# A change to a kernel

A Trainium2 kernel in Tile. Each change is traced through the code before it is run; then its result is given, and at the end why.

## The inputs

From the reference program:

~~~python
D_MODEL = 1024
BATCH = 1
SEQ = 256
DEPTH = 4
N_MIXERS = 4
N_S5 = (DEPTH + 3) // 4
N_GLA = (DEPTH + 2) // 4
N_DIFF = (DEPTH + 1) // 4
N_SSD = DEPTH // 4
EXPAND = 2
D_INNER = EXPAND * D_MODEL
EPS = 1e-6
MEM_LEN = 256
X_HEADS = 4
X_HEAD_DIM = 128
D_X = X_HEADS * X_HEAD_DIM
D_GATE = D_INNER + D_X
S5_GROUP = 16
S5_GROUPS = D_INNER // S5_GROUP
S5_STATE = 64
S5_CHUNK = 64
GLA_HEADS = 4
GLA_DK = D_MODEL // 2 // GLA_HEADS
GLA_DV = D_INNER // GLA_HEADS
GLA_RANK = 16
GLA_TAU = 16.0
GLA_CHUNK = 32
DIFF_HEADS = 16
DIFF_HALF = D_INNER // DIFF_HEADS // 2
DIFF_VDIM = 2 * DIFF_HALF
Q_BLOCK = 128
ROPE_THETA = 10000.0
MAX_POS_OFFSET = 4096
SSD_HEAD_DIM = 64
SSD_HEADS = D_INNER // SSD_HEAD_DIM
SSD_GROUPS = 8
SSD_HPG = SSD_HEADS // SSD_GROUPS
SSD_STATE = 128
SSD_CONV = 4
SSD_CONV_CH = D_INNER + 2 * SSD_GROUPS * SSD_STATE
SSD_CHUNK = 64
S5_IN = D_INNER + D_GATE + D_X
GLA_IN = 2 * GLA_HEADS * GLA_DK + D_INNER + GLA_RANK + D_GATE + D_X
F32 = jnp.float32
~~~

The reference program's inputs, by name, type and shape:

~~~text
x: float32 [1, 256, 1024]
mem: float32 [1, 256, 1024]
positions: int32 [1, 256]
norm_g: float32 [4, 1024]
w_out: float32 [4, 2560, 1024]
mem_norm_g: float32 [1024]
w_mem_kv: float32 [4, 1024, 1024]
xq_g: float32 [4, 128]
xk_g: float32 [4, 128]
s5_w_in: float32 [1, 1024, 5120]
s5_lam_re: float32 [1, 128, 64]
s5_lam_im: float32 [1, 128, 64]
s5_log_step: float32 [1, 128]
s5_b_re: float32 [1, 128, 64, 16]
s5_b_im: float32 [1, 128, 64, 16]
s5_c_re: float32 [1, 128, 16, 64]
s5_c_im: float32 [1, 128, 16, 64]
s5_d: float32 [1, 2048]
s5_w_glu: float32 [1, 2048, 2048]
gla_w_in: float32 [1, 1024, 6160]
gla_w_gk2: float32 [1, 16, 512]
gla_b_gk2: float32 [1, 512]
gla_norm_g: float32 [1, 512]
diff_w_in: float32 [1, 1024, 9216]
diff_q_g: float32 [1, 64]
diff_k_g: float32 [1, 64]
diff_lq1: float32 [1, 64]
diff_lk1: float32 [1, 64]
diff_lq2: float32 [1, 64]
diff_lk2: float32 [1, 64]
diff_subln_g: float32 [1, 128]
ssd_w_in: float32 [1, 1024, 7200]
ssd_conv_w: float32 [1, 4, 4096]
ssd_conv_b: float32 [1, 4096]
ssd_dt_bias: float32 [1, 32]
ssd_a_log: float32 [1, 32]
ssd_d: float32 [1, 32]
ssd_norm_g: float32 [1, 2048]
~~~

## The kernel

This version passes the check below. Parts that the changes do not touch are left out, as marked.

~~~python
import math
from contextlib import ExitStack
from itertools import chain
import concourse.bass as bass
import concourse.tile as tile
from concourse import mybir
from concourse.masks import make_identity
F32 = mybir.dt.float32
F32R = mybir.dt.float32r
I32 = mybir.dt.int32
AF = mybir.ActivationFunctionType
ALU = mybir.AluOpType
AX = mybir.AxisListType
MUL, ADD, SUB = ALU.mult, ALU.add, ALU.subtract
P = 128
DM = 1024
DI = 2048
DX = 512
EPS = 1e-6
PI = 3.1415925
TWO_PI_1 = 6.28125
TWO_PI_2 = 0.0019350051879882812
TWO_PI_3 = 3.0199159819567e-07
MAGIC = 12582912.0
def bc(ap, axis, n):
    v = ap.unsqueeze(axis)
    s = list(v.shape)
    s[axis] = n
    return v.to_broadcast(s)
class Net:
    def __init__(self, ctx, tc, a):
        self.nc, self.tc, self.a, self.ctx = tc.nc, tc, a, ctx
        nc = self.nc
        E = ctx.enter_context
        self.const = E(tc.tile_pool(name="const", bufs=1))
        self.wp = E(tc.tile_pool(name="wp", bufs=1))
        self.bp = E(tc.tile_pool(name="base", bufs=1))
        self.smp = E(tc.tile_pool(name="sm", bufs=3))
        self.psp = E(tc.tile_pool(name="ps", bufs=1, space=bass.MemoryType.PSUM))
        self.n = 0
        self.fill, self.keep = [], 0
        self.plan, self.ready, self.loaded = [], {}, 0
        self.ident = self.const.tile([P, P], F32, name="ident")
        make_identity(nc, self.ident)
        self.mhalf = self.const.tile([P, 16], F32, name="mhalf")
# ... lines 46 to 48 left out
        self.norm_g, = self.gains("normg", [(a["norm_g"].rearrange("a b -> (a b)"), 32)], nc.gpsimd)
    def tick(self, n=1):
        while n and len(self.fill) > self.keep:
            if next(self.fill[0], self) is self:
                self.fill.pop(0)
            else:
                n -= 1
    def drain(self, left=0):
        while len(self.fill) > left:
            for _ in self.fill.pop(0):
                pass
    def name(self, s):
        self.n += 1
        return f"{s}_{self.n}"
    def t4(self, pool, tag, bufs=1, dt=F32):
        return pool.tile([P, 1024], dt, tag=tag, name=self.name(tag), bufs=bufs)
    def pool(self, name, side="left"):
        return self.tc.tile_pool(name=name, bufs=1, side=side, reuse_waits="tile")
    def hT_slot(self, dt=F32R):
        return self.t4(self.bp, "hT", 4, dt).rearrange("p (k t) -> p k t", k=4)
    def sm(self, n, tag, bufs=None):
        return self.smp.tile([P, n], F32, tag=tag, name=self.name(tag), **({} if bufs is None else {"bufs": bufs}))
    def ps(self):
        return self.psp.tile([P, 512], F32, tag="ps", name=self.name("ps"), bufs=3)
    def ps2(self):
        return self.psp.tile([P, 512], F32, tag="ps2", name=self.name("ps2"), bufs=1)
    def acc(self):
        return self.psp.tile([P, 2, 512], F32, tag="acc", name=self.name("acc"), bufs=2)
    def rstd(self, ss, n, cnt):
        nc = self.nc
        v = self.sm(n, f"rv{n}")
        nc.gpsimd.tensor_scalar(v, ss, 1.0 / cnt, EPS, MUL, ADD)
        r = self.sm(n, f"rr{n}")
        nc.gpsimd.tensor_tensor(r, v, self.mhalf[:, :n], ALU.pow)
        return r
    def split(self, src, hi, lo, scale=None):
        nc = self.nc
        if scale is None:
            nc.scalar.copy(hi, src)
            nc.vector.tensor_tensor(lo, src, hi.bitcast(F32), SUB)
        else:
            nc.scalar.activation(hi, src, AF.Copy, scale=scale)
            nc.vector.scalar_tensor_tensor(lo, src, scale, hi.bitcast(F32), MUL, SUB)
    def gains(self, name, parts, queue):
        nc = self.nc
        n = sum(r for _, r in parts)
        t = self.smp.tile([n, P], F32, name=f"{name}n", bufs=1)
# ... lines 96 to 102 left out
        g = self.const.tile([P, n], F32, name=name)
        nc.vector.tensor_copy(g, ps[:, :n])
        return [g[:, i:j] for i, j in out]
    def all_gains(self):
        a = self.a
        flat = lambda v: v.rearrange("a b -> (a b)")
        self.mem_g, self.s5_d, self.gla_b, self.ssd_g, self.gla_g, self.diff_g, xq, xk = self.gains("gains", [
            (a["mem_norm_g"], 8), (a["s5_d"][0], 16), (a["gla_b_gk2"][0], 4), (a["ssd_norm_g"][0], 16),
            (a["gla_norm_g"][0], 4), (a["diff_subln_g"][0], 1), (flat(a["xq_g"]), 4), (flat(a["xk_g"]), 4)], self.nc.sync)
        self.qsc = self.const.tile([P, 4], F32, name="qsc")
        self.nc.vector.scalar_tensor_tensor(self.qsc, xq, float(P) ** -0.5, xk, MUL, MUL)
    def norm_T(self, xt, g, slot, pool, whole=False):
# ... lines 115 to 140 left out
    def norm_x(self, x, i):
        return self.norm_T([x[:, 0, :], x[:, 1, :]], self.norm_g[:, 8 * i:8 * i + 8], self.hT_slot,
                           self.xp)
    def trans_split(self, src, slot, perm=False, gain=None):
        nc = self.nc
        hi, lo = slot(), slot()
        for kp in range(2):
            ps = (self.ps2() if kp else self.ps()).rearrange("p (k t) -> p k t", k=2)
            for kk in range(2):
                for t in range(2):
                    k = kp * 2 + kk
                    nc.tensor.transpose(ps[:, kk, t * P:(t + 1) * P], src[:, t, k * P:(k + 1) * P], self.ident)
            if gain is not None:
                for kk in range(2):
                    k = kp * 2 + kk
                    self.split(ps[:, kk, :], hi[:, k, :], lo[:, k, :], gain[:, k:k + 1])
            elif perm:
                self.split(ps.rearrange("p k (h s j) -> p (k h) s j", h=2, s=4),
                           *(v[:, kp * 2:kp * 2 + 2, :].rearrange("p k (h j s) -> p (k h) s j", h=2, s=4)
                             for v in (hi, lo)))
            else:
                self.split(ps, hi[:, kp * 2:kp * 2 + 2, :], lo[:, kp * 2:kp * 2 + 2, :])
        return [(hi[:, k, :], lo[:, k, :]) for k in range(4)]
    def weights(self, w, nk, c, exact=True):
        per = max(1, 1024 // c)
        out = []
        for k0 in range(0, nk, per):
            m = min(per, nk - k0)
            raw, hi, lo = (pool.tile([P, 1024], dt, tag=tag, name=self.name(tag), bufs=5 if tag == "raw" else 4) if pool else None
# ... lines 170 to 178 left out
    def open_split(self):
        self.wp2 = self.ctx.enter_context(self.pool("split", "right"))
    def mm3(self, out, s, m, start, stop):
        mm = self.nc.tensor.matmul
        if len(s) == 1:
            mm(out, s[0], m[0], start=start, stop=stop)
        else:
            mm(out, s[0], m[0], start=start, stop=False)
            mm(out, s[0], m[1], start=False, stop=False)
            mm(out, s[1], m[0], start=False, stop=stop)
    def enlist(self, blocks):
        n = len(self.plan)
        self.plan += blocks
        return n
    def block(self, n):
        self.ahead(n + 1)
        return self.ready.pop(n)
    def ahead(self, n):
        while self.loaded <= min(n, len(self.plan) - 1):
            self.ready[self.loaded] = self.weights(*self.plan[self.loaded])
            self.loaded += 1
    def linear(self, *args):
        for _ in self.linear_steps(*args):
            pass
# ... lines 203 to 221 left out
    def out_order(self):
        return [(r, cb) for cb in range(2) for r in (4, 0, 1, 2)] + [(3, 0), (3, 1)]
    def branches(self, moT, brT):
        return lambda r: moT if r == 4 else brT[4 * r:4 * r + 4]
    def out_proj(self, *args):
        for _ in self.out_steps(*args):
            pass
# ... lines 229 to 255 left out
    def open_mem(self):
        nc, a = self.nc, self.a
        self.xp = self.ctx.enter_context(self.pool("xattn", "right"))
        m = [self.t4(self.xp, "xv"), self.t4(self.xp, "xk")]
        for t in range(2):
            nc.scalar.dma_start(m[t], a["mem"][0, t * P:(t + 1) * P, :])
        self.mem = m
    def norm_mem(self):
        n = iter(range(4))
        slot = lambda: self.xp.tile([P, 4, 256], F32R, name=f"mem{next(n)}")
        self.memT = self.norm_T(self.mem, self.mem_g, slot, self.xp)
    def headnorm(self, src):
        nc = self.nc
        sq = self.t4(self.xp, "xt", 3)
        nc.scalar.activation(sq, src, AF.Square)
        ss = self.sm(8, "ss8")
        nc.vector.tensor_reduce(ss, sq.rearrange("p (h d) -> p h d", d=P), AX.X, ADD)
        r = self.rstd(ss, 8, P)
        v = src.rearrange("p (h d) -> p h d", d=P)
        nc.vector.tensor_tensor(v, v, bc(r, 2, P), MUL)
    def head_T(self, src, out, scale=None):
        nc = self.nc
        v = src.rearrange("p (t h d) -> p t h d", t=2, h=4)
# ... lines 279 to 288 left out
    def mem_kv(self, i):
        nc = self.nc
        k, v = self.t4(self.xp, "xt", 3), self.t4(self.xp, "xv")
        vv = [k, v]
        def evac(nb, acc, c):
            nc.scalar.copy(vv[nb].rearrange("p (t c) -> p t c", t=2), acc)
        self.linear(self.memT, self.a["w_mem_kv"][i], 0, 1024, evac)
        self.headnorm(k)
        kT = self.head_T(k, self.t4(self.xp, "xk").rearrange("p (h t) -> p h t", h=4))
        self.kv = kT, v.rearrange("p (t c) -> p t c", t=2)
    def xattn(self, i, qx, zx, perm=False):
        nc = self.nc
        kT, v = self.kv
        self.headnorm(qx)
        self.tick()
        qT = self.head_T(qx, self.t4(self.xp, "xt", 3).rearrange("p (h t) -> p h t", h=4), self.qsc[:, i:i + 1])
        mo = self.t4(self.xp, "xt", 3).rearrange("p (t c) -> p t c", t=2)
        zv = zx.rearrange("p (t c) -> p t c", t=2)
        def scores(t):
            rs = self.sm(4, "xrs")
            pr = (self.t4(self.xp, "xt", 3) if t else self.t4(self.xp, "pr")).rearrange("p (h m) -> p h m", h=4)
            sums = self.sm(4, "xsum")
            for hp in range(2):
                s = self.ps().rearrange("p (h m) -> p h m", h=2)
                for hh in range(2):
                    h = hp * 2 + hh
                    nc.tensor.matmul(s[:, hh, :], qT[:, h, t * P:(t + 1) * P], kT[:, h, :], start=True, stop=True)
                mx = self.sm(2, "xmx")
                nc.vector.tensor_reduce(mx, s, AX.X, ALU.max, negate=True)
                for hh in range(2):
                    h = hp * 2 + hh
                    nc.scalar.activation(pr[:, h, :], s[:, hh, :], AF.Exp, bias=mx[:, hh:hh + 1],
                                         accum_out=sums[:, h:h + 1])
            nc.vector.reciprocal(rs, sums)
            return pr, rs
        def output(t, pr, rs):
            pT = self.t4(self.xp, "pT").rearrange("p (h m q) -> p h m q", h=4, m=2)
            for hp in range(2):
                tp = self.ps().rearrange("p (h m q) -> p h m q", h=2, m=2)
                for hh in range(2):
                    for mh in range(2):
                        nc.tensor.transpose(tp[:, hh, mh, :], pr[:, hp * 2 + hh, mh * P:(mh + 1) * P], self.ident)
                (nc.scalar.copy if hp else nc.vector.tensor_copy)(pT[:, hp * 2:hp * 2 + 2], tp)
            self.tick()
            pv = self.ps()
            for h in range(4):
                for mh in range(2):
                    nc.tensor.matmul(pv[:, h * P:(h + 1) * P], pT[:, h, mh, :], v[:, mh, h * P:(h + 1) * P],
                                     start=mh == 0, stop=mh == 1)
            for h in range(4):
                sl = slice(h * P, (h + 1) * P)
                nc.vector.scalar_tensor_tensor(mo[:, t, sl], pv[:, sl], rs[:, h:h + 1], zv[:, t, sl], MUL, MUL)
        self.tick()
        s0 = scores(0)
        self.tick()
        s1 = scores(1)
        output(0, *s0)
        output(1, *s1)
        self.tick()
        slot = lambda: self.t4(self.bp, "xq", 2, F32R).rearrange("p (k t) -> p k t", k=4)
        return self.trans_split(mo, slot, perm)
    def silu_tanh(self, z, t):
        nc = self.nc
        nc.scalar.activation(t, z, AF.Tanh, scale=0.5)
        nc.vector.scalar_tensor_tensor(z, t, 1.0, z, ADD, MUL)
    def qx_zx(self, *args):
        out = []
        for _ in self.qx_zx_steps(out, *args):
            pass
        return out
    def qx_zx_steps(self, out, xT, w, col, silu=True):
        nc = self.nc
        v2 = lambda t: t.rearrange("p (t c) -> p t c", t=2)
        def evac(nb, acc, c):
            out.append(self.t4(self.bp, "xq", 2))
            if nb == 0 and silu:
                nc.scalar.activation(v2(out[0]), acc, AF.Silu)
            else:
                nc.scalar.copy(v2(out[-1]), acc)
        return self.linear_steps(xT, w, col, 2 * DX, evac)
    def branch_slot(self, p):
        n = iter(range(8))
        return lambda: (self.t4(p, "brT", 4, F32R).rearrange("p (k t) -> p k t", k=4) if next(n) < 4
                        else self.hT_slot())
    def linear2(self, *args):
        for _ in self.linear2_steps(*args):
            pass
    def linear2_steps(self, xT, w, col0, ncols, evac, psum=None):
        nk = len(xT)
        c = 2048 // nk
        n0 = self.enlist([(w[:, col0 + i * c:col0 + i * c + c], nk, c, len(xT[0]) == 2) for i in range(ncols // c)])
        def steps():
            for i in range(ncols // c):
                ws = self.block(n0 + i)
                for b in range(c // P):
                    f = i * c // P + b
                    if f % 2 == 0:
                        ps = (psum or self.ps)().rearrange("p (c t) -> p c t", c=2)
                    for k in range(nk):
                        self.mm3(ps[:, f % 2, :], tuple(v[:, b * P:(b + 1) * P] for v in ws[k]), xT[k], k == 0,
                                 k == nk - 1)
                    if f % 2:
                        evac(f // 2, ps)
                yield
        return steps()
    def s5_tables(self, p, tp):
        nc, a = self.nc, self.a
        t0, t1, t2 = (self.t4(tp, f"tab{n}") for n in range(3))
        nat = t0[0:64, 0:384].rearrange("p (n x) -> p n x", n=3)
        nc.scalar.dma_start(nat[:, 0, :], a["s5_lam_re"][0].rearrange("(g two) p -> g (two p)", two=2))
# ... lines 399 to 408 left out
        def T(nm):
            i = next(cnt)
            return t1[:, 64 * i:64 * i + 64]
# ... lines 412 to 414 left out
        V = nc.vector
# ... lines 416 to 425 left out
        pw = tp.tile([P, 2, 4, 64], F32, name="s5pw")
        pwc = tp.tile([P, 2, 4, 64], F32, name="s5pwc")
        pwb = tp.tile([P, 2, 4, 64], F32, name="s5pwb")
        lp = p.tile([P, 2, 8, 64], F32, name="s5lp")
# ... lines 430 to 438 left out
        V.reciprocal(den, den)
        V.tensor_scalar(nr, L1[0], 1.0, None, SUB)
        co = tp.tile([P, 2, 64], F32, name="s5co")
        V.tensor_tensor(u1, nr, lre, MUL)
# ... lines 443 to 446 left out
        V.tensor_tensor(u4, nr, lim, MUL)
        V.tensor_tensor(u3, u3, u4, SUB)
        V.tensor_tensor(co[:, 1, :], u3, den, MUL)
        tmp = t2.rearrange("p (n m g) -> p n m g", n=4, m=4)
        def cmul(o, x, y, m):
            t = [tmp[:, i, :m, :] if m else tmp[:, i, 0, :] for i in range(4)]
            V.tensor_tensor(t[0], x[0], y[0], MUL)
            V.tensor_tensor(t[1], x[1], y[1], MUL)
            V.tensor_tensor(o[0], t[0], t[1], SUB)
            V.tensor_tensor(t[2], x[0], y[1], MUL)
            V.tensor_tensor(t[3], x[1], y[0], MUL)
            V.tensor_tensor(o[1], t[2], t[3], ADD)
# ... lines 459 to 472 left out
        i32 = p.tile([P, 32], F32, name="i32")
# ... lines 474 to 477 left out
        for i, (t, n) in enumerate(((pwc, 4), (pwb, 4), (lp[:, :, 0:1, :], 16))):
            t2 = p.tile([P, 2, t.shape[2], 64 // n, 2, n], F32, name=f"s5tw{i}")
            for c in range(2):
                v = t[:, c].rearrange("p e (k g) -> p (e k) g", g=n)
                V.tensor_copy(t2[:, c].rearrange("p e k c g -> p (e k) c g"), bc(v, 2, 2))
            twice.append(t2)
        return i32, lp, *twice
    def s5_unit(self, ub, V, p, tab, fix, gT):
        nc, a = self.nc, self.a
        vec = nc.vector
        i32, lp, pwc, pwb, lp0 = tab
        bpad, bpps, cps, tms = fix
        tm = tms[ub % len(tms)]
        t_ = lambda shape, tag, bufs=1: p.tile(shape, F32, tag=tag, name=self.name(tag), bufs=bufs)
        g0 = ub * 16
        gs = slice(g0, g0 + 16)
        halves = [(slice(64 * h, 64 * h + 64), slice(16 * h, 16 * h + 16)) for h in range(2)]
        braw = t_([P, 2, 16, 16], "braw", 2)
        for c, nm in enumerate(("s5_b_re", "s5_b_im")):
            nc.sync.dma_start(braw[:, c], a[nm][0, 32 * ub:32 * ub + 32].rearrange("(g two) p h -> (two p) g h", two=2))
        bt = t_([P, 4, 2, 4, 16], "bt")
        nc.gpsimd.tensor_copy(bt.rearrange("p r c g h -> p r c (g h)"), braw.rearrange("p c (r g) h -> p r c (g h)", g=4))
        cnat = t_([P, 2, 4, 64], "cnat")
        for c, nm in enumerate(("s5_c_re", "s5_c_im")):
            nc.gpsimd.dma_start(
                cnat[:, c], a[nm][0, 32 * ub:32 * ub + 32].rearrange("(r g) h p -> (g h) r p", r=4))
        for c in range(2):
            for ps_, hs_ in halves:
                nc.scalar.copy(bpad[ps_, c, :, hs_], braw[ps_, c])
        ct = t_([P, 4, 2, 4, 16], "ct")
        psc = self.ps().rearrange("p (c r x) -> p c r x", c=2, r=4)
        idv = self.ident.rearrange("p (g two h) -> p g two h", two=2, h=16)
# ... lines 510 to 514 left out
        nc.scalar.copy(ct.rearrange("p r c g h -> p c r (g h)"), psc)
        def scaled(dst, src, tb, k, conj):
            sv = bc(src.rearrange("p c g h -> p (c g) h"), 2, 4)
            w1, w2 = (t_([P, 2, 4, 4, 16], f"q{i}") for i in range(2))
            for i, t in enumerate((w1, w2)):
                pw = tb[:, i, :, k].rearrange("p e c g -> p (c g) e")
                vec.tensor_tensor(t.rearrange("p c g e h -> p (c g) e h"), sv, bc(pw, 3, 16), MUL)
            vec.tensor_tensor(dst[:, 0], w1[:, 0], w2[:, 1], SUB)
            if conj:
                vec.scalar_tensor_tensor(dst[:, 1], w1[:, 1], -1.0, w2[:, 0], MUL, SUB)
            else:
                vec.tensor_tensor(dst[:, 1], w1[:, 1], w2[:, 0], ADD)
        E = t_([P, 2, 16, 64], "E", 2)
        for sb in range(4):
            l0 = 4 * sb
            ls = slice(l0, l0 + 4)
            bu = t_([P, 2, 4, 4, 16], "bu", 2)
            bpp = bpps[sb % 2]
            scaled(bu, bt[:, sb], pwb, 4 * ub + sb, False)
            for c in range(2):
                for ps_, hs_ in halves:
                    nc.scalar.copy(bpp[ps_, c, :, :, hs_], bu[ps_, c])
            pm = t_([P, 2, 4, P], "pm", 2)
            for c in range(2):
                tp = self.ps().rearrange("p (g x) -> p g x", g=4)
# ... lines 540 to 546 left out
            nc.scalar.copy(E[:, :, ls, :], dps)
        kt = t_([P, 4, P], "kt")
        for sb in range(4):
            l0 = 4 * sb
            cu = t_([P, 2, 4, 4, 16], "cu")
            scaled(cu, ct[:, sb], pwc, 4 * ub + sb, True)
            cp = cps[(4 * ub + sb) % len(cps)]
            for c in range(2):
                for ps_, hs_ in halves:
                    nc.scalar.copy(cp[ps_, c, :, :, hs_], cu[ps_, c])
            kps = self.ps()
            for c in range(2):
                for g in range(4):
                    nc.tensor.matmul(kps[32 * g:32 * g + 32, :P], bpad[:, c, l0 + g, :],
                                     cp[:, c, g].rearrange("p l x -> p (l x)"), start=c == 0, stop=c == 1)
            f = 4 * ub + sb
            vec.scalar_tensor_tensor(kt[:, sb, 0:32], i32, self.s5_d[:, f:f + 1], kps[:, 0:32], MUL, ADD)
            nc.scalar.copy(kt[:, sb, 32:], kps[:, 32:P])
        tv = tm.rearrange("p (b g) x -> p b g x", g=4)
        for s in range(4):
            for g in range(4):
                nc.sync.dma_start(tv[32 * s:32 * s + 32, :, g, 32 * s:], kt[32 * g:32 * g + 32, :, :P - 32 * s])
        Ev = E.rearrange("p c g (J i) -> p c g J i", i=8)
        def step(dst, src, e, n):
            prod = t_([P, 2, 2, 16, n], f"sa{n}")
            if n == 1:
                sv, f = src.rearrange("p c g n -> p c (g n)"), bc(lp[:, :, e, gs], 2, 2)
                vec.tensor_tensor(prod.rearrange("p x c g n -> p x c (g n)"), bc(sv, 1, 2), f, MUL)
            else:
                sv, f = src.rearrange("p c g n -> p (c g) n"), lp0[:, :, 0, ub].rearrange("p x c g -> p x (c g)")
                vec.tensor_tensor(prod.rearrange("p x c g n -> p x (c g) n"), bc(sv, 1, 2), bc(f, 3, n), MUL)
            vec.tensor_tensor(dst, dst, prod[:, 0], ADD)
            vec.tensor_tensor(dst[:, 0], dst[:, 0], prod[:, 1, 1], SUB)
            vec.tensor_tensor(dst[:, 1], dst[:, 1], prod[:, 1, 0], ADD)
        for i in range(1, 8):
# ... lines 582 to 585 left out
        cv = lambda c: bc(Ev[:, c, :, 0:7, 7], 3, 7)
        for c, (y0, y1, op) in enumerate(((0, 1, SUB), (1, 0, ADD))):
            f1 = t_([P, 16, 7, 7], "fx", 1)
            f2 = t_([P, 16, 7, 7], "fy", 1)
            dst = Ev[:, c, :, 1:8, 0:7]
            vec.tensor_tensor(f1, cv(0), pv(y0), MUL)
# ... lines 592 to 595 left out
        for sb in range(4):
            l0 = 4 * sb
            cp = cps[(4 * ub + sb) % len(cps)]
            if sb % 2 == 0:
                y2 = self.ps2().rearrange("p (u t j) -> p u t j", u=2, t=4)
            y = y2[:, sb % 2]
            for t in range(4):
                for g in range(4):
                    nc.tensor.matmul(y[32 * g:32 * g + 32, t, :], tm[:, l0 + g, 32 * t:32 * t + 32], V[:, :, l0 + g, :],
                                     start=True, stop=False)
                for c in range(2):
                    for g in range(4):
                        nc.tensor.matmul(y[32 * g:32 * g + 32, t, 1:64], cp[:, c, g, t, :], E[:, c, l0 + g, 0:63],
                                         start=False, stop=c == 1)
            nc.scalar.activation(gT[4 * ub + sb].rearrange("p (h t j) -> p t h j", h=2, t=4),
                                 y.rearrange("p t (h j) -> p t h j", h=2), AF.Gelu_apprx_tanh)
    def open_x(self):
        nc, a = self.nc, self.a
        xp = self.ctx.enter_context(self.pool("x", "right"))
        self.x = xp.tile([P, 2, DM], F32, name="x")
        nc.scalar.dma_start(self.x, a["x"][0].rearrange("(t p) d -> p t d", p=P))
    def layer0(self):
        nc, tc, a = self.nc, self.tc, self.a
        w = a["s5_w_in"][0]
        with self.pool("l0") as lp_:
            gTs = [lp_.tile([P, 4, 256], F32, tag="brT", name=f"gT{i}", bufs=4) for i in range(4)]
            gT = [gTs[k // 4][:, k % 4, :] for k in range(16)]
            with self.pool("l0a", "right") as p0:
                xp = [p0.tile([P, DM], F32, name=f"xp{h}") for h in range(2)]
                src = a["x"][0].rearrange("(h j s) d -> h s j d", h=2, s=4)
                for h in range(2):
                    for s in range(4):
                        (nc.sync if s % 2 else nc.scalar).dma_start(xp[h][32 * s:32 * s + 32, :], src[h, s])
                hT = self.norm_T(xp, self.norm_g[:, 0:8], lambda: self.hT_slot(F32), p0,
                                 True)
                tab = self.s5_tables(lp_, p0)
            with self.pool("s5") as p:
                bpad = p.tile([P, 2, 16, 32], F32, name="bpad")
                bpps = [p.tile([P, 2, 4, 4, 32], F32, name=f"bpp{i}") for i in range(2)]
                cps = [p.tile([P, 2, 4, 4, 32], F32, name=f"cp{i}") for i in range(8)]
                tms = [p.tile([P, 16, P], F32, name=f"tm{i}") for i in range(2)]
                for t in [bpad] + bpps + tms + cps:
                    nc.gpsimd.memset(t, 0.0)
                Vs, xs = [], []
                zs = [self.hT_slot(F32) for _ in range(2)]
                def evac_u(nb, acc, c):
                    Vs.append(self.t4(p, "V", 2).rearrange("p (h g j) -> p h g j", h=2, j=32))
                    for h in range(2):
                        nc.vector.transpose(Vs[-1][:, h].rearrange("p g j -> p (g j)"), acc[:, h, :])
                def keep_z(nb, ps):
                    nc.scalar.copy(zs[nb // 2][:, 2 * (nb % 2):2 * (nb % 2) + 2, :], ps)
                us = [self.linear_steps(hT, w, ub * 512, 512, evac_u) for ub in (0, 1)]
                us.append(self.linear2_steps(hT, w, DI, DI // 2, keep_z, lambda: self.acc()[:, 0, :]))
                us += [self.linear_steps(hT, w, ub * 512, 512, evac_u) for ub in (2, 3)]
                us.append(self.qx_zx_steps(xs, hT, w, 2 * DI, False))
                self.fill = us
                self.drain(5)
                self.all_gains()
                for ub, n in enumerate((4, 4, 2, 2)):
                    unit = self.s5_unit(ub, Vs[ub], p, tab, (bpad, bpps, cps, tms), gT)
                    with tc.high_priority(offset=200):
                        next(unit)
                    self.tick(n)
                    with tc.high_priority(offset=200):
                        next(unit, None)
            self.open_x()
            self.open_split()
            self.open_mem()
            with self.pool("l0b") as p:
                hs = []
                for k in range(2):
                    hi = self.t4(self.xp, "xt", 3, F32R).rearrange("p (k t) -> p k t", k=4) if k else p.tile(
                        [P, 4, 256], F32R, name=f"hhi{k}")
                    lo = self.t4(self.xp, ("pr", "pT")[k], 1, F32R).rearrange("p (k t) -> p k t", k=4)
                    for i in range(4):
                        self.split(hT[4 * k + i][0], hi[:, i, :], lo[:, i, :])
                        hs.append((hi[:, i, :], lo[:, i, :]))
                self.drain(1)
                z2 = self.linear2_steps(hs, w, DI + DI // 2, DI // 2, lambda nb, ps: gate(nb + 4, ps))
                self.drain()
                zx, qx = xs
                gp = []
                for k in range(4):
                    hi, lo = (p.tile([P, 4, 256], F32R, name=f"g{n}{k}") for n in ("hi", "lo"))
                    self.split(gTs[k], hi, lo)
                    gp += [(hi[:, i, :], lo[:, i, :]) for i in range(4)]
                zs += [p.tile([P, 4, 256], F32, name=f"z{k}") for k in range(2)]
                zT = lambda nb: zs[nb // 2][:, 2 * (nb % 2):2 * (nb % 2) + 2, :]
                def gate(nb, z):
                    th = p.tile([P, 2, 256], F32, tag="th", name=self.name("th"), bufs=1)
                    nc.scalar.activation(th, z, AF.Tanh, scale=0.5)
                    nc.vector.scalar_tensor_tensor(zT(nb), th, 1.0, z, ADD, MUL)
                    nc.vector.scalar_tensor_tensor(zT(nb), zT(nb), 0.25, gTs[nb // 2][:, 2 * (nb % 2):2 * (nb % 2) + 2, :],
                                                   MUL, MUL)
                for _ in z2:
                    pass
                for nb in range(4):
                    gate(nb, zT(nb))
                slot = self.branch_slot(lp_)
                brT, cur = [], []
                def evac_glu(nb, ps):
                    th = p.tile([P, 2, 256], F32, tag="th", name=self.name("th"), bufs=1)
                    nc.scalar.activation(th, ps, AF.Tanh, scale=0.5)
                    br = zT(nb)
                    nc.vector.scalar_tensor_tensor(br, th, 1.0, br, ADD, MUL)
                    if nb % 2 == 0:
                        cur[:] = [slot(), slot()]
                    hi, lo = (c[:, 2 * (nb % 2):2 * (nb % 2) + 2, :] for c in cur)
                    pv = lambda t: t.rearrange("p k (h j s) -> p (k h) s j", h=2, s=4)
                    self.split(br.rearrange("p k (h s j) -> p (k h) s j", h=2, s=4), pv(hi), pv(lo))
                    brT.extend((hi[:, i, :], lo[:, i, :]) for i in range(2))
                self.norm_mem()
                self.mem_kv(0)
                self.silu_tanh(zx, self.t4(self.xp, "xt", 3))
                nc.vector.tensor_scalar(zx, zx, 0.5, None, MUL)
                self.fill = [self.linear2_steps(gp, a["s5_w_glu"][0], 0, DI, evac_glu)]
                moT = self.xattn(0, qx, zx, True)
                self.drain()
                self.out_proj(self.out_order(), self.branches(moT, brT), a["w_out"][0], self.x)
    def level_masks(self, p):
        nc = self.nc
        mask = p.tile([P, 6, 32], F32, name="lmask")
        for i, m in enumerate((16, 8, 4, 2, 1)):
            full = p.tile([P, P], F32, tag="lfull", name=self.name("lfull"), bufs=2)
            nc.gpsimd.memset(full, 0.0)
# ... lines 721 to 732 left out
    def layer1(self):
        nc, tc, a = self.nc, self.tc, self.a
        V = nc.vector
        w = a["gla_w_in"][0]
        hT = self.norm_x(self.x, 1)
        with self.pool("gla") as p:
            t4 = lambda nm, bufs=1: p.tile([P, 1024], F32, tag=nm, name=self.name(nm), bufs=bufs)
            ht = lambda t: t.rearrange("p (h t) -> p h t", h=4)
            mask = self.level_masks(p)
            att0 = p.tile([P, 4, 256], F32, name="att0")
            att1 = p.tile([P, 4, P], F32, name="att1")
# ... lines 744 to 746 left out
            w2 = p.tile([16, 512], F32, name="gw2")
# ... lines 748 to 750 left out
            for k in range(8):
                self.mm3(ps[:16, :256], ws[k], hT[k], k == 0, k == 7)
            gk = p.tile([16, 256], F32, name="gk")
            nc.scalar.copy(gk, ps[:16, :256])
# ... lines 755 to 765 left out
            V.tensor_scalar(u_, e_, 1.0, None, ADD)
            V.scalar_tensor_tensor(e_, u_, -1.0, e_, ADD, SUB)
            nc.scalar.activation(u_, u_, AF.Ln)
            V.tensor_tensor(u_, u_, e_, SUB)
            for h in range(4):
                V.tensor_tensor_scan(ht(b_)[:, h, :], ht(m_)[:, h, :], ht(u_)[:, h, :], 0.0, ADD, SUB)
            qF, kF = t4("qF"), t4("kF")
            def evac_qk(nb, ps):
                t, i = (qF, nb) if nb < 2 else (kF, nb - 2)
                nc.scalar.activation(ht(t)[:, 2 * i:2 * i + 2, :], ps, AF.Copy,
                                     scale=float(P) ** -0.5 if nb < 2 else 1.0)
            self.linear2(hT, w, 0, 1024, evac_qk)
            v2 = lambda t: t.rearrange("p (t c) -> p t c", t=2)
            slot = self.branch_slot(p)
            brT, vz, xs, pend = [], [], [], []
            def evac_v(_, acc, c):
                vz.append(t4("v", 2))
                nc.scalar.copy(v2(vz[-1]), acc)
            def evac_z(_, acc, c):
                vz.append(t4("z", 2))
                nc.scalar.activation(v2(vz[-1]), acc, AF.Silu)
            def proj(h):
                return chain(self.linear_steps(hT, w, 1024 + h * 512, 512, evac_v),
                             self.linear_steps(hT, w, 3088 + h * 512, 512, evac_z))
            self.fill = [proj(0), proj(1), self.qx_zx_steps(xs, hT, w, 5136), proj(2), proj(3)]
            self.fill.append(self.out_steps(self.out_order(), lambda r: self.branches(moT, brT)(r), a["w_out"][1], self.x))
            self.keep = 4
            cacc = p.tile([P, 8, 32], F32, name="cacc")
# ... lines 794 to 796 left out
            for li, m in enumerate((128, 64, 32, 16, 8, 4, 2, 1, 0)):
                if m:
# ... lines 799 to 801 left out
                    d = t4("d", 2)
                    V.tensor_tensor(blk(d), blk(b_), bc(blk(b_)[:, :, m - 1], 2, 2 * m), SUB)
                    nc.scalar.activation(d, d, AF.Abs)
                    nc.scalar.activation(d, d, AF.Exp, scale=-1.0 / 16.0)
                    V.tensor_tensor(blk(qe)[:, :, m:], blk(qF)[:, :, m:], blk(d)[:, :, m:], MUL)
                    V.tensor_tensor(blk(ke)[:, :, :m], blk(kF)[:, :, :m], blk(d)[:, :, :m], MUL)
                else:
                    qe, ke = qF, kF
                self.tick()
                qh, kh = ht(qe), ht(ke)
                ps = self.ps()
# ... lines 813 to 837 left out
                else:
# ... lines 839 to 849 left out
                    else:
                        ct = p.tile([P, 8, 32], F32, tag="ct", name=self.name("ct"), bufs=2)
# ... lines 852 to 893 left out
    def reduce_angle(self, ang, n, r):
        V = self.nc.vector
        V.tensor_scalar(n, ang, 1.0 / (2.0 * math.pi), MAGIC, MUL, ADD)
        V.tensor_scalar(n, n, MAGIC, None, SUB)
        V.scalar_tensor_tensor(r, n, -TWO_PI_1, ang, MUL, ADD)
        V.scalar_tensor_tensor(r, n, -TWO_PI_2, r, MUL, ADD)
        V.scalar_tensor_tensor(r, n, -TWO_PI_3, r, MUL, ADD)
        V.tensor_scalar(r, r, PI, -PI, ALU.min, ALU.max)
    def rope_tables(self, p, t0):
        nc, a = self.nc, self.a
        V = nc.vector
        pi = p.tile([P, 2], I32, name="posi")
        nc.gpsimd.dma_start(pi, a["positions"][0].rearrange("(t p) -> p t", p=P))
        pf = p.tile([P, 2], F32, name="posf")
# ... lines 908 to 911 left out
        T = lambda i: t0[:, 64 * i:64 * i + 64].rearrange("p (t i) -> p t i", t=2)
# ... lines 913 to 922 left out
        for i, (nm, sc) in enumerate((("diff_q_g", 0.125), ("diff_k_g", 1.0))):
# ... lines 924 to 926 left out
            C = p.tile([P, 2, 2, 32], F32, name=f"rC{i}")
            S = p.tile([P, 2, 2, 32], F32, name=f"rS{i}")
# ... lines 929 to 933 left out
    def layer2(self):
        nc, tc, a = self.nc, self.tc, self.a
        V = nc.vector
        w = a["diff_w_in"][0]
        lam_init = 0.8 - 0.6 * math.exp(-0.3 * 2)
        hT = self.norm_x(self.x, 2)
        with self.pool("diff") as p:
# ... lines 941 to 946 left out
            le = p.tile([P, 4], F32, name="le")
            V.tensor_reduce(le[:, 0:2], lv[:, 0::2, :], AX.X, ADD)
            nc.scalar.activation(le[:, 0:2], le[:, 0:2], AF.Exp)
            V.tensor_tensor(le[:, 2:3], le[:, 1:2], le[:, 0:1], SUB)
            V.tensor_scalar(le[:, 3:4], le[:, 2:3], -lam_init, None, ADD)
            nlam = le[:, 3:4]
            sg = p.tile([P, 4], F32, name="sg")
            V.tensor_scalar(sg, self.diff_g.to_broadcast([P, 4]), 1.0 - lam_init, None, MUL)
            mask = p.tile([P, 256], F32, name="cmask")
            nc.gpsimd.memset(mask, 0.0)
            nc.gpsimd.affine_select(mask[:, P:], mask[:, P:], [[-1, P]], ALU.is_ge, -1e30, base=0, channel_multiplier=1)
            t4 = lambda nm, bufs=1: p.tile([P, 1024], F32, tag=nm, name=self.name(nm), bufs=bufs)
            v2 = lambda t: t.rearrange("p (t c) -> p t c", t=2)
            def qk(nb, col0, C, S, out):
                return self.linear_steps(hT, w, col0 + nb * 512, 512, lambda _, acc, c: rotated(acc, C, S, out, col0 == 0))
            def rotated(acc, C, S, out, query):
                if later:
# ... lines 964 to 971 left out
                if query:
                    rq = p.tile([P, 16], F32, tag="rq", name=self.name("rq"), bufs=2)
# ... lines 974 to 986 left out
            def turned(o, out):
                T = t4("qkT", 4).rearrange("p (h t) -> p h t", h=4)
                for hp in range(2):
                    ps = self.ps().rearrange("p (h t) -> p h t", h=2)
                    for hh in range(2):
                        for t in range(2):
                            h = hp * 2 + hh
                            nc.tensor.transpose(ps[:, hh, t * P:(t + 1) * P], v2(o)[:, t, h * P:(h + 1) * P], self.ident)
                    nc.scalar.copy(T[:, 2 * hp:2 * hp + 2, :], ps)
                out.append(T)
            brT, later = [], []
            slot = self.branch_slot(p)
            def proj(nb, out):
                def evac_v(_, acc, c):
                    later.pop()()
                    out.append(t4("v", 2))
                    nc.scalar.copy(v2(out[-1]), acc)
                def evac_z(_, acc, c):
                    out.append(t4("z", 2))
                    nc.scalar.activation(v2(out[-1]), acc, AF.Silu)
                return chain(qk(nb, 0, *rt[0], out), qk(nb, 2048, *rt[1], out),
                             self.linear_steps(hT, w, 4096 + nb * 512, 512, evac_v),
                             self.linear_steps(hT, w, 6144 + nb * 512, 512, evac_z))
            def attend(rq, qT, kT, vv, zz, waits=range(8)):
                sums = [self.sm(4, "dsm"), self.sm(4, "dsm")]
                outs = {}
                def scores(t, h):
                    nk = P * (t + 1)
                    mx = self.sm(2, "dmx")
                    den = self.sm(1, "dden")
                    pr = p.tile([P, 2, 256], F32, tag="pr", name=self.name("pr"), bufs=3)
                    for c in range(2):
                        sl = slice(64 * c, 64 * c + 64)
                        s = self.ps()[:, :nk]
                        nc.tensor.matmul(s, qT[sl, h, t * P:(t + 1) * P], kT[sl, h, :nk], start=True, stop=True)
                        V.tensor_tensor_reduce(pr[:, c, :nk], s, mask[:, 256 - nk:], 1.0, -3e38, ADD, ALU.max,
                                               mx[:, c:c + 1])
                    V.scalar_tensor_tensor(mx, mx, -1.0, rq[:, t, h, :], MUL, MUL)
                    for c in range(2):
                        nc.scalar.activation(pr[:, c, :nk], pr[:, c, :nk], AF.Exp, bias=mx[:, c:c + 1],
                                             scale=rq[:, t, h, c:c + 1], accum_out=den if c else sums[t][:, h:h + 1])
                    kap = self.sm(1, "dkap")
                    V.reciprocal(den, den)
                    V.scalar_tensor_tensor(kap, den, nlam, sums[t][:, h:h + 1], MUL, MUL)
                    V.scalar_tensor_tensor(pr[:, 0, :nk], pr[:, 1, :nk], kap, pr[:, 0, :nk], MUL, ADD)
                    return pr
                def output(t, h, pr):
# ... lines 1034 to 1040 left out
                    wT = p.tile([P, 256], F32, tag="wT", name=self.name("wT"), bufs=2)
# ... lines 1042 to 1056 left out
                    r = self.rstd(ss, 4, P)
                    V.tensor_tensor(r, r, sums[t], MUL)
                    for h in range(4):
                        sl = slice(h * P, (h + 1) * P)
                        V.scalar_tensor_tensor(v2(zz)[:, t, sl], os_[:, sl], r[:, h:h + 1], v2(zz)[:, t, sl], MUL, MUL)
                todo = [(t, h) for t in range(2) for h in range(4)]
                prs = [scores(*todo[0])]
                for i in range(8):
                    if i < 7:
                        with tc.high_priority(offset=100):
                            prs.append(scores(*todo[i + 1]))
                    if i == 1 and pend:
                        brT.extend(self.trans_split(pend.pop(), slot, gain=sg))
                    if i in waits:
                        self.tick()
                    output(*todo[i], prs[i])
                pend.append(v2(zz))
            cur, xs, pend = [[] for _ in range(4)], [], []
            self.fill = [proj(nb, cur[nb]) for nb in range(3)]
            self.fill += [self.qx_zx_steps(xs, hT, w, 8192), proj(3, cur[3])]
            self.fill.append(self.out_steps(self.out_order(), lambda r: self.branches(moT, brT)(r), a["w_out"][2], self.x))
            self.drain(5)
            attend(*cur[0])
# ... lines 1080 to 1088 left out
            attend(*cur[3], (0, 1, 3, 4, 5, 7))
            self.tick(2)
            brT.extend(self.trans_split(pend.pop(), slot, gain=sg))
            self.drain()
    def layer3(self):
        nc, tc, a = self.nc, self.tc, self.a
        V = nc.vector
        w = a["ssd_w_in"][0]
        v2 = lambda t: t.rearrange("p (t c) -> p t c", t=2)
        hT = self.norm_x(self.x, 3)
        with self.pool("ssd") as p:
            T = lambda shape, tag, bufs=1, dt=F32: p.tile(shape, dt, tag=tag, name=self.name(tag), bufs=bufs)
# ... lines 1101 to 1136 left out
            def evac_dt(_, acc, c):
                V.tensor_tensor(dt, acc, bc(pb[:, 0], 1, 2), ADD)
            self.linear(hT, w, 4096, 32, evac_dt)
            nc.scalar.activation(e, dt, AF.Abs)
            nc.scalar.activation(e, e, AF.Exp, scale=-1.0)
            V.tensor_scalar(m, dt, 0.0, None, ALU.max)
            V.tensor_scalar(u, e, 1.0, None, ADD)
            fl = lambda t: t.rearrange("p t h -> p (t h)")
            V.scalar_tensor_tensor(fl(e), fl(u), -1.0, fl(e), ADD, SUB)
            nc.scalar.activation(u, u, AF.Ln)
            V.tensor_tensor(u, u, e, SUB)
            V.tensor_tensor(dt, u, m, ADD)
            nc.scalar.activation(pb[:, 1], pb[:, 1], AF.Exp)
            da = T([P, 2, 32], "da")
            V.tensor_tensor(da, dt, bc(pb[:, 1], 1, 2), MUL)
            def conv(col0, tag, bufs, out):
                def evac(_, ps):
                    o = T([P, 2, 256], tag, bufs)
                    for c in range(2):
                        b = col0 // P + c
                        nc.scalar.activation(o[:, c, :], ps[:, c, :], AF.Identity, bias=cw[:, 4, b:b + 1],
                                             scale=cw[:, 3, b:b + 1])
                        for j in range(1, 4):
                            V.scalar_tensor_tensor(o[:, c, j:], ps[:, c, :256 - j], cw[:, 3 - j, b:b + 1], o[:, c, j:],
                                                   MUL, ADD)
                    nc.scalar.activation(o, o, AF.Silu)
                    out.append(o)
                return self.linear2_steps(hT, w, col0, 256, evac)
            ssq = T([P, 2, 4], "ssq")
            brT = []
            slot = self.branch_slot(p)
            def proj(gp, out):
                def evac_z(_, acc, c):
                    out.append(self.t4(p, "z", 2))
                    nc.scalar.activation(v2(out[-1]), acc, AF.Silu)
                return chain(conv(2048 + gp * 256, "bm", 2, out), conv(3072 + gp * 256, "cm", 2, out),
                             *(conv((2 * gp + i) * 256, "xf", 4, out) for i in range(2)),
                             self.linear_steps(hT, w, 4128 + gp * 512, 512, evac_z))
            def scan(gp, bm, cm, xf0, xf1, zz):
                xf = [xf0, xf1]
                xt = T([P, 2, 512], "xt", 2)
# ... lines 1178 to 1183 left out
                def decays(b):
                    gi, blk = b // 2, gp * 4 + b
                    if b % 2 == 0:
                        ps = self.ps2()
# ... lines 1188 to 1237 left out
            def scale():
                if not sc:
                    ss = self.sm(2, "ss2")
                    V.tensor_reduce(ss, ssq, AX.X, ADD)
                    sc.append(self.rstd(ss, 2, DI))
                return sc[0]
# ... lines 1244 to 1301 left out
_INS = ['x', 'mem', 'positions', 'norm_g', 'w_out', 'mem_norm_g', 'w_mem_kv', 'xq_g', 'xk_g',
# ... lines 1303 to 1306 left out
def kernel(**inputs):
# ... lines 1308 to 1312 left out
    for name in _INS:
        v = np.ascontiguousarray(inputs[name])
        arrays[f"in_{name}_dram"] = v
        args[name] = nc.dram_tensor(f"in_{name}_dram", v.shape, mybir.dt.from_np(v.dtype), kind="ExternalInput").ap()
    out = nc.dram_tensor("out_0_dram", (1, 256, DM), F32, kind="ExternalOutput").ap()
# ... lines 1318 to 1322 left out
~~~

## The check

Each version is built for the chip and then run in the instruction-level simulator with its race detector on. The run must end, and the outputs must be finite and agree with the reference within bounds. A version can fail by a data race, a semaphore race, a deadlock, NaN or inf, wrong values, a read of memory that it has not written, or a refusal by the build. The simulator fills memory that was never written with NaN and refuses most reads of bytes that still belong to an earlier tile. Tile gives a tile its slot at its first write; tiles of one tag take their slots in the order in which the code first writes them, while other ready work may be reordered; a deadlock over slots is found when the kernel is built. The race detector takes semaphore waits and drains, with what follows from them, as order. Queue order serves between TensorE's matmuls and transposes, except in the row-tile case below; on another engine it does not order a compute instruction's write after an earlier compute instruction's read, whatever the distance. It also counts as data races, when nothing orders them, two engines on one PSUM bank and 32-partition quadrant, reads included; two matmuls from different row tiles of one tiling mode into one bank and quadrant; and two Pool instructions in which different Q7 cores both read or both write the same 16 partitions, the cores being counted from each operand's start partition. A wait on an engine's compute instruction covers its earlier compute instructions. Most reads of SBUF or PSUM bytes last written under another tensor's name are refused, padding included.

## Change 1, to the kernel above

~~~diff
--- before.py
+++ after.py
@@ -486,7 +486,7 @@
         nc, a = self.nc, self.a
         vec = nc.vector
         i32, lp, pwc, pwb, lp0 = tab
-        bpad, bpps, cps, tms = fix
+        bpad, bpps, cps, tms, Es = fix
         tm = tms[ub % len(tms)]
         t_ = lambda shape, tag, bufs=1: p.tile(shape, F32, tag=tag, name=self.name(tag), bufs=bufs)
         g0 = ub * 16
@@ -524,7 +524,7 @@
                 vec.scalar_tensor_tensor(dst[:, 1], w1[:, 1], -1.0, w2[:, 0], MUL, SUB)
             else:
                 vec.tensor_tensor(dst[:, 1], w1[:, 1], w2[:, 0], ADD)
-        E = t_([P, 2, 16, 64], "E", 2)
+        E = Es[ub % 2]
         for sb in range(4):
             l0 = 4 * sb
             ls = slice(l0, l0 + 4)
@@ -631,9 +631,14 @@
                 tab = self.s5_tables(lp_, p0)
             with self.pool("s5") as p:
                 bpad = p.tile([P, 2, 16, 32], F32, name="bpad")
+                cps = [p.tile([P, 2, 4, 4, 32], F32, name=f"cp{i}") for i in (4, 5, 6, 7)]
+                tms = [p.tile([P, 16, P], F32, name="tm1")]
+                Es = [p.tile([P, 2, 16, 64], F32, name=f"E{i}") for i in range(2)]
+                for _ in range(2):
+                    self.t4(p, "V", 2)
+                cps = [p.tile([P, 2, 4, 4, 32], F32, name=f"cp{i}") for i in range(4)] + cps
+                tms.insert(0, p.tile([P, 16, P], F32, name="tm0"))
                 bpps = [p.tile([P, 2, 4, 4, 32], F32, name=f"bpp{i}") for i in range(2)]
-                cps = [p.tile([P, 2, 4, 4, 32], F32, name=f"cp{i}") for i in range(8)]
-                tms = [p.tile([P, 16, P], F32, name=f"tm{i}") for i in range(2)]
                 for t in [bpad] + bpps + tms + cps:
                     nc.gpsimd.memset(t, 0.0)
                 Vs, xs = [], []
@@ -652,7 +657,7 @@
                 self.drain(5)
                 self.all_gains()
                 for ub, n in enumerate((4, 4, 2, 2)):
-                    unit = self.s5_unit(ub, Vs[ub], p, tab, (bpad, bpps, cps, tms), gT)
+                    unit = self.s5_unit(ub, Vs[ub], p, tab, (bpad, bpps, cps, tms, Es), gT)
                     with tc.high_priority(offset=200):
                         next(unit)
                     self.tick(n)
@@ -668,17 +673,14 @@
                         [P, 4, 256], F32R, name=f"hhi{k}")
                     lo = self.t4(self.xp, ("pr", "pT")[k], 1, F32R).rearrange("p (k t) -> p k t", k=4)
                     for i in range(4):
-                        self.split(hT[4 * k + i][0], hi[:, i, :], lo[:, i, :])
+                        src = hT[4 * k + i][0]
+                        nc.vector.tensor_copy(hi[:, i, :], src)
+                        nc.vector.tensor_tensor(lo[:, i, :], src, hi[:, i, :].bitcast(F32), SUB)
                         hs.append((hi[:, i, :], lo[:, i, :]))
                 self.drain(1)
                 z2 = self.linear2_steps(hs, w, DI + DI // 2, DI // 2, lambda nb, ps: gate(nb + 4, ps))
                 self.drain()
                 zx, qx = xs
-                gp = []
-                for k in range(4):
-                    hi, lo = (p.tile([P, 4, 256], F32R, name=f"g{n}{k}") for n in ("hi", "lo"))
-                    self.split(gTs[k], hi, lo)
-                    gp += [(hi[:, i, :], lo[:, i, :]) for i in range(4)]
                 zs += [p.tile([P, 4, 256], F32, name=f"z{k}") for k in range(2)]
                 zT = lambda nb: zs[nb // 2][:, 2 * (nb % 2):2 * (nb % 2) + 2, :]
                 def gate(nb, z):
@@ -689,8 +691,6 @@
                                                    MUL, MUL)
                 for _ in z2:
                     pass
-                for nb in range(4):
-                    gate(nb, zT(nb))
                 slot = self.branch_slot(lp_)
                 brT, cur = [], []
                 def evac_glu(nb, ps):
@@ -705,10 +705,18 @@
                     self.split(br.rearrange("p k (h s j) -> p (k h) s j", h=2, s=4), pv(hi), pv(lo))
                     brT.extend((hi[:, i, :], lo[:, i, :]) for i in range(2))
                 self.norm_mem()
+                gp = []
+                for k in range(4):
+                    hi, lo = (p.tile([P, 4, 256], F32R, name=f"g{n}{k}") for n in ("hi", "lo"))
+                    self.split(gTs[k], hi, lo)
+                    gp += [(hi[:, i, :], lo[:, i, :]) for i in range(4)]
+                for nb in range(4):
+                    gate(nb, zT(nb))
+                self.fill = [self.linear2_steps(gp, a["s5_w_glu"][0], 0, DI, evac_glu)]
+                self.tick(2)
                 self.mem_kv(0)
                 self.silu_tanh(zx, self.t4(self.xp, "xt", 3))
                 nc.vector.tensor_scalar(zx, zx, 0.5, None, MUL)
-                self.fill = [self.linear2_steps(gp, a["s5_w_glu"][0], 0, DI, evac_glu)]
                 moT = self.xattn(0, qx, zx, True)
                 self.drain()
                 self.out_proj(self.out_order(), self.branches(moT, brT), a["w_out"][0], self.x)
~~~

### Trace

1. The hunks in order.
 - `fix` gains a fifth member, `Es`.
 - `E = Es[ub % 2]` replaces a tile of tag "E" with bufs 2.
 - Pool "s5" is declared in another order: cp4 to cp7, tm1, E0, E1, two `self.t4(p, "V", 2)` calls whose results are dropped, cp0 to cp3, tm0, then bpp0 and bpp1.
 - `unit` is passed `Es`.
 - In "l0b" the split of hT becomes `nc.vector.tensor_copy` plus the subtraction.
 - The `gp` splits and `gate(0..3)` move below `norm_mem()`.
 - The GLU `self.fill` is created before `mem_kv(0)`, with a new `self.tick(2)`. This touches tags "ps", "th", "brT", "raw" and the hi/lo weight tags, and the list `self.plan`.

2. Declaration order. `cps` ends as cp0..cp3 + [cp4..cp7], so index i is still cp i. `tms.insert(0, ...)` gives [tm0, tm1], so `tms[ub % len(tms)]` is unchanged. The memset loop still names bpad, both bpps, both tms and all eight cps. Every tile that is zero outside its scattered writes is therefore still zeroed under its own name.

3. Do E0 and E1 get read before they are written? They are not memset. For each sb, `nc.scalar.copy(E[:, :, ls, :], dps)` fills four of the 16 groups over all 64 columns, and sb 0..3 covers groups 0..15. The reads through `Ev` and `E[:, c, l0 + g, 0:63]` follow. Unit 2 rewrites E0 after unit 0's matmuls. Those are accesses to one tile, for which Tile tracks write-after-read. The size is 2*16*64*4 = 8 KiB each, the same two buffers as before, so space does not grow here.

4. Do the two dropped "V" tiles hold slots? A tile takes its slot at its first write, and these are never written. The four real V tiles from `evac_u` share the two slots as before. What the builder says about a tile without accessors is not printed; nothing visible makes it an error.

5. The hT split. `tensor_copy` writes hi (F32R, SBUF) from an F32 SBUF tile, and `lo` subtracts `hi.bitcast(F32)`. VectorE already writes F32R outputs in `split` (the lo operand), so the output type is not new there. The copy and its reader are consecutive on VectorE; per the Trainium skill's VectorE page the DRAIN does not protect a same-engine read-after-write, but Tile tracks this dependency and emits the wait. All partitions start at 0. No fault follows.

6. Moved gates. `gate(nb, zT(nb))` for nb 0..3 uses zs[0], zs[1], gTs[0], gTs[1]; the z2 gates use nb 4..7, that is zs[2], zs[3], gTs[2], gTs[3]. These are disjoint. The only shared scratch is "th" with bufs 1, taken in code order. Is zT(0) gated before `evac_glu(0)` reads it? Yes: the gates precede `self.fill` and `tick(2)`. The "brT" slots are those of the gTs. All readers of the gTs (splits, gates) come before the first `slot()` write, so they can be released. That question closes on those lines.

7. PSUM over the ticks. GLU has nk = 16, so c = 2048 // 16 = 128, one f per step, 16 steps. `self.keep` is 0 in layer 0. `tick(2)` runs f = 0 and f = 1, opening and closing one "ps" tile through `evac(0, ps)`. No GLU tile is left open across `mem_kv(0)`.

8. Weight loading. Enlistment in `linear2_steps` is immediate: `n0 = self.enlist([...])` adds 16 GLU blocks, n0..n0+15. `block(n)` runs `self.ahead(n + 1)`, which loads every plan entry in order up to n+1. Step f = 0 loads n0 and n0+1; step f = 1 loads n0+2. After `tick(2)`, `loaded` is n0+3, and only n0 and n0+1 have been used.

9. What happens in `mem_kv(0)`? It calls `self.linear(self.memT, ...)`, which runs `linear_steps` to its end. The body of `linear_steps` is left out. The printed interface points to the same plan: it is called eagerly in layer 0 to fix an order, and `self.fill` and `drain` are used in enlistment order. With that, its blocks start at n0+16. Its first `block(n0+16)` calls `ahead(n0+17)`, which emits the loads of n0+3..n0+15 (13 GLU blocks) before the mem_kv blocks.

10. Slots for those loads. For a GLU block `weights` has per = 1024 // 128 = 8 and nk = 16, hence two tiles per block in each tag. gp entries are pairs, so `exact` is True and hi and lo are made. The printed bufs are 5 for raw and 4 for hi and lo. Block n0+2 and the 13 blocks make 28 hi tiles on 4 slots, all first written before the first mem_kv hi tile. With four slots, mem_kv's first hi tile needs the release of the tile four places earlier, which belongs to block n0+14. Its readers are the GLU matmuls of f = 14.

11. Can those GLU matmuls run earlier than their place in the code? Ready work may be reordered, so this must be tested. After `mem_kv` the GLU steps come from ticks in `xattn`: f = 2 after `headnorm(qx)`, f = 3 before `scores(0)`, f = 4 after it. Step f = 4 opens a new tile of tag "ps" (`(psum or self.ps)()`, bufs 3). `scores(0)` takes two "ps" tiles before it in code, and tiles of one tag are first written in code order. The first write of those is `nc.tensor.matmul(s[:, hh, :], qT..., kT[:, h, :], ...)`, which reads kT. kT comes from `head_T(k, ...)`, and k from the mem_kv matmuls.

12. Closing the circle. The mem_kv matmuls need hi tiles whose slots wait on GLU f = 14. GLU f = 14 needs its "ps" tile, later in tag order than the `scores(0)` tiles. Those tiles wait on kT, which waits on the mem_kv matmuls. Even f = 4 sits behind it. The body of `head_T` is left out, but the circle does not depend on which PSUM tag it uses. No data-dependent choice opens it.

13. Did the old order avoid this? Before, `mem_kv(0)` enlisted and consumed its blocks with no unfinished generator ahead of it in the plan. GLU was enlisted afterwards, and `xattn` ticked through it in plan order. Likewise z2 is enlisted after the last `us` entry and used after it, so plan order was use order. The new order breaks that: a consumer enlisted last is consumed before 14 earlier blocks.

14. Weighing. The E, V, gate and split changes close on printed lines. The certain fault, given that `linear_steps` uses the same plan, is a wait cycle between the hi/lo (and raw) weight slots and the "ps" order, met on every schedule and detectable while building. The remaining doubt is the unprinted `linear_steps`. The forecast is a deadlock.

Verdict before the run: it deadlocks (chance of passing: 6 in 100).

### Result

The version deadlocked.

~~~text
DeadlockException: Deadlock detected!
Tile hi_432_3313 (needed by I-3316, InstTensorCopy from kernel.py::87) is waiting for a slot of tag 'hi' of pool 'split' (bufs=4); all of that tag's slots are held by hi_414_3231, hi_417_3237, hi_426_3301, hi_429_3307.
Tile raw_446_3342 (needed by I-3345, InstDMACopy from kernel.py::173) is waiting for a slot of tag 'raw' of pool 'wp' (bufs=5); all of that tag's slots are held by raw_431_3312, raw_434_3318, raw_437_3324, raw_440_3330, raw_443_3336.
If the tiles on a line above must be live at the same time, raise bufs= for their tag or give some of them another tag.
  line 1326, in kernel: with tile.TileContext(nc) as tc, ExitStack() as ctx:
~~~

## Trying a fix

Steps 9 to 12 found this. `hi_432_3313`, of tag 'hi' (bufs=4), and `raw_446_3342`, of tag 'raw' (bufs=5), fit the GLU loads that `ahead` emits before mem_kv's. To keep the two early steps, the repair enlists only the two early GLU blocks before `mem_kv(0)` and the other 14 after it.

~~~diff
--- before.py
+++ after.py
@@ -713,7 +713,7 @@
                 for nb in range(4):
                     gate(nb, zT(nb))
-                self.fill = [self.linear2_steps(gp, a["s5_w_glu"][0], 0, DI, evac_glu)]
-                self.tick(2)
+                self.linear2(gp, a["s5_w_glu"][0], 0, 256, evac_glu)
                 self.mem_kv(0)
+                self.fill = [self.linear2_steps(gp, a["s5_w_glu"][0], 256, DI - 256, lambda nb, ps: evac_glu(nb + 1, ps))]
                 self.silu_tanh(zx, self.t4(self.xp, "xt", 3))
                 nc.vector.tensor_scalar(zx, zx, 0.5, None, MUL)
~~~

Plan order is again use order: two GLU blocks, mem_kv, then 14 GLU blocks. Columns 0 to 255 give `evac_glu(0)`; the rest start at 256 with `nb + 1`, so `zT`, `cur` and the slots keep their order. The xattn ticks keep the old parity, so at most one "ps" tile stays open. Left risks are the reordered "s5" and "l0b" placement and the two unwritten V tiles, which the first fault may have hidden. They weigh little. Chance of passing: 85 in 100.

The patched version passed the check.

The pass confirms that the deadlock is gone once plan order is use order, with two GLU blocks still consumed before `mem_kv(0)`. It does not test the reordered "s5" tiles or the moved splits one by one, and the patched version was not run on a chip. The patch cures the fault for the check and gives up nothing of the change. Enlisting all 16 blocks after `mem_kv(0)` would also mend it, but loses the early steps.

## Why change 1 failed

`ahead` loads the one list `self.plan` strictly in order, and tiles of one tag are first written in code order, a rule that the check states. Unused blocks enlisted ahead of a wanted one are therefore loaded first and hold their slots until they are used. When they need more slots than the tags have, and their own matmuls stand behind the work that wants the later block, nothing can go on. Before the change `mem_kv(0)` ran before the GLU generator was enlisted, so no unused GLU block stood ahead of its weights.

On a chip. The build stops while the instructions are being ordered, so no program exists and nothing reaches a chip.

The trace in hindsight. The cause was reached. Steps 8 to 12 decided it, and they hold. Step 9 rested on the left-out `linear_steps`, and steps 10 and 12 partly on `weights` and `head_T`; the full hi and raw tags and the pass fit that reading. The cycle likely bites earlier than argued: the hi slots seem held by n0+2 and n0+3, so f = 2 was likely already blocked, where step 12 argued the circle from f = 4. `Es`, the dropped V tiles, the VectorE split of hT and the moved gates all stand in the patched version, whose pass shows no fault in them together.

To carry over. When a generator enlists weight blocks before other work that takes blocks from the same plan, check whether all its blocks are used before that work. If not, the in-order prefetch loads the unused ones first, and that deadlocks when they need more slots than the tags have and their users depend on that work or stand behind it in a tag's order.
